# Prompt expert phase: one combined expert-row gather replaced by separate gathers of the two expert tables, with their own ring semaphores

A Trainium2 kernel in raw Bass, reviewed for correctness before it was run.

## The reference

~~~python
import jax
import jax.numpy as jnp
from jax import lax
import numpy as np
D_MODEL = 1024
BATCH = 1
SEQ = 1024
DEPTH = 1
DEC_BATCH = 8
DEC_SEQ = 16
PAST_LEN = 256
CHUNK = 64
EPS = 1e-6
NEG_INF = -1e30
N_HEADS_A = 8
N_KV_A = 2
GROUP_A = N_HEADS_A // N_KV_A
HEAD_DIM_A = 64
WINDOW = 128
WIN_CHUNKS = WINDOW // CHUNK
BAND = (WIN_CHUNKS + 1) * CHUNK
N_HEADS_B = 4
DK_B = 128
DV_B = 256
Q_A = N_HEADS_A * HEAD_DIM_A
KV_A = N_KV_A * HEAD_DIM_A
Q_B = N_HEADS_B * DK_B
V_B = N_HEADS_B * DV_B
D_IN = Q_A + 2 * KV_A + 2 * Q_B + 2 * V_B + 2 * D_MODEL
SPLITS = (Q_A,
          Q_A + KV_A,
          Q_A + 2 * KV_A,
          Q_A + 2 * KV_A + Q_B,
          Q_A + 2 * KV_A + 2 * Q_B,
          Q_A + 2 * KV_A + 2 * Q_B + V_B,
          Q_A + 2 * KV_A + 2 * Q_B + 2 * V_B)
N_KEYS = 128
N_EXPERTS = N_KEYS * N_KEYS
PEER_HEADS = 8
PEER_QDIM = 256
PEER_HALF = PEER_QDIM // 2
PEER_TOPK = 16
PEER_BLOCK = 128
kernel_name = 'streaming_swa_retention_peer_step'
def rmsnorm(x, g):
    xf = x.astype(jnp.float32)
    y = xf * lax.rsqrt(jnp.mean(xf * xf, axis=-1, keepdims=True) + EPS)
    return y.astype(x.dtype) * g
def alibi_slopes():
    return 2.0 ** (-8.0 * jnp.arange(1, N_HEADS_A + 1, dtype=jnp.float32) / N_HEADS_A)
def retention_log_decay():
    return jnp.log1p(-(2.0 ** (-5.0 - jnp.arange(N_HEADS_B, dtype=jnp.float32))))
def project(h, w_in, b_gate):
    lead = h.shape[:-1]
    z = h @ w_in
    qa, ka, va, qb, kb, vb, rg, bg = jnp.split(z, SPLITS, axis=-1)
    ga, gb = jnp.split(bg + b_gate, 2, axis=-1)
    qa = qa.reshape(*lead, N_KV_A, GROUP_A, HEAD_DIM_A)
    ka = ka.reshape(*lead, N_KV_A, HEAD_DIM_A)
    va = va.reshape(*lead, N_KV_A, HEAD_DIM_A)
    qb = qb.reshape(*lead, N_HEADS_B, DK_B)
    kb = kb.reshape(*lead, N_HEADS_B, DK_B) * (DK_B ** -0.5)
    vb = vb.reshape(*lead, N_HEADS_B, DV_B)
    rg = rg.reshape(*lead, N_HEADS_B, DV_B)
    return qa, ka, va, qb, kb, vb, rg, ga, gb
def swa_attend(q, k, v, q_pos, k_pos, k_valid, sinks):
    s = jnp.einsum('...qkgd,...skd->...kgqs', q, k).astype(jnp.float32) * (HEAD_DIM_A ** -0.5)
    qp = q_pos[..., :, None]
    kp = k_pos[..., None, :]
    dist = jnp.abs(qp - kp).astype(jnp.float32)
    slopes = alibi_slopes().reshape(N_KV_A, GROUP_A, 1, 1)
    s = s - slopes * dist[..., None, None, :, :]
    qc = qp // CHUNK
    kc = kp // CHUNK
    allowed = k_valid[..., None, :] & (kc <= qc) & (kc >= qc - WIN_CHUNKS)
    s = jnp.where(allowed[..., None, None, :, :], s, NEG_INF)
    sink = sinks.astype(jnp.float32).reshape(N_KV_A, GROUP_A, 1, 1)
    m = jnp.maximum(jnp.max(s, axis=-1, keepdims=True), sink)
    p = jnp.exp(s - m)
    denom = jnp.sum(p, axis=-1, keepdims=True) + jnp.exp(sink - m)
    p = (p / denom).astype(v.dtype)
    return jnp.einsum('...kgqs,...skd->...qkgd', p, v)
def swa_prompt(qa, ka, va, sinks):
    b, s_len = ka.shape[:2]
    n_c = s_len // CHUNK
    q = qa.reshape(b, n_c, CHUNK, N_KV_A, GROUP_A, HEAD_DIM_A)
    pad = ((0, 0), (WIN_CHUNKS * CHUNK, 0), (0, 0), (0, 0))
    kp = jnp.pad(ka, pad).reshape(b, n_c + WIN_CHUNKS, CHUNK, N_KV_A, HEAD_DIM_A)
    vp = jnp.pad(va, pad).reshape(b, n_c + WIN_CHUNKS, CHUNK, N_KV_A, HEAD_DIM_A)
    k_band = jnp.concatenate([kp[:, j:j + n_c] for j in range(WIN_CHUNKS + 1)], axis=2)
    v_band = jnp.concatenate([vp[:, j:j + n_c] for j in range(WIN_CHUNKS + 1)], axis=2)
    q_pos = jnp.arange(s_len, dtype=jnp.int32).reshape(n_c, CHUNK)
    k_pos = (jnp.arange(n_c, dtype=jnp.int32)[:, None] - WIN_CHUNKS) * CHUNK + jnp.arange(BAND, dtype=jnp.int32)[None, :]
    o = swa_attend(q, k_band, v_band, q_pos, k_pos, k_pos >= 0, sinks)
    return o.reshape(b, s_len, Q_A), ka[:, s_len - WINDOW:], va[:, s_len - WINDOW:]
def swa_sample(qa, ka, va, cache_k, cache_v, sinks):
    b, n_new = ka.shape[:2]
    k_all = jnp.concatenate([cache_k.astype(ka.dtype), ka], axis=1)
    v_all = jnp.concatenate([cache_v.astype(va.dtype), va], axis=1)
    q_pos = PAST_LEN + jnp.arange(n_new, dtype=jnp.int32)
    k_pos = jnp.concatenate([PAST_LEN - WINDOW + jnp.arange(WINDOW, dtype=jnp.int32), q_pos])
    o = swa_attend(qa, k_all, v_all, q_pos, k_pos, k_pos >= 0, sinks)
    return o.reshape(b, n_new, Q_A), k_all[:, n_new:], v_all[:, n_new:]
def retention_chunk(q, k, v, state):
    n_len = q.shape[1]
    lg = retention_log_decay()
    n = jnp.arange(n_len, dtype=jnp.float32)
    diff = n[:, None] - n[None, :]
    intra = jnp.where(diff >= 0, jnp.exp(jnp.maximum(diff, 0.0) * lg[:, None, None]), 0.0)
    qf = q.astype(jnp.float32)
    kf = k.astype(jnp.float32)
    vf = v.astype(jnp.float32)
    st = state.astype(jnp.float32)
    scores = jnp.einsum('blhd,bmhd->bhlm', qf, kf) * intra
    o = jnp.einsum('bhlm,bmhv->blhv', scores, vf)
    o = o + jnp.einsum('blhd,bhdv->blhv', qf, st) * jnp.exp((n[:, None] + 1.0) * lg)[None, :, :, None]
    k_dec = kf * jnp.exp((n_len - 1.0 - n)[:, None] * lg)[None, :, :, None]
    new_state = jnp.exp(n_len * lg)[None, :, None, None] * st + jnp.einsum('blhd,blhv->bhdv', k_dec, vf)
    return o, new_state
def retention_prompt(qb, kb, vb):
    b, s_len = qb.shape[:2]
    n_c = s_len // CHUNK
    def to_chunks(a):
        return jnp.swapaxes(a.reshape(b, n_c, CHUNK, *a.shape[2:]), 0, 1)
    def step(carry, inp):
        qi, ki, vi = inp
        o, carry = retention_chunk(qi, ki, vi, carry)
        return carry, o
    s0 = jnp.zeros((b, N_HEADS_B, DK_B, DV_B), jnp.float32)
    s_fin, o = lax.scan(step, s0, (to_chunks(qb), to_chunks(kb), to_chunks(vb)))
    return jnp.swapaxes(o, 0, 1).reshape(b, s_len, N_HEADS_B, DV_B), s_fin
def retention_output(o, rg):
    mu = jnp.mean(o, axis=-1, keepdims=True)
    var = jnp.mean(jnp.square(o - mu), axis=-1, keepdims=True)
    on = ((o - mu) * lax.rsqrt(var + EPS)).astype(rg.dtype)
    y = on * jax.nn.silu(rg)
    return y.reshape(*y.shape[:-2], V_B)
def merge_branches(oa, ob, ga, gb, w_branch_a, w_branch_b, w_out):
    mix = jax.nn.sigmoid(ga) * (oa @ w_branch_a) + jax.nn.sigmoid(gb) * (ob @ w_branch_b)
    return mix @ w_out
def peer_ffn(h, w_q, sub_k1, sub_k2, expert_u, expert_v):
    lead = h.shape[:-1]
    ht = h.reshape(-1, D_MODEL)
    n_tok = ht.shape[0]
    n_blk = -(-n_tok // PEER_BLOCK)
    ht = jnp.pad(ht, ((0, n_blk * PEER_BLOCK - n_tok), (0, 0)))
    q = (ht @ w_q).reshape(-1, PEER_HEADS, PEER_QDIM)
    s1 = jnp.einsum('thd,nd->thn', q[..., :PEER_HALF], sub_k1).astype(jnp.float32)
    s2 = jnp.einsum('thd,nd->thn', q[..., PEER_HALF:], sub_k2).astype(jnp.float32)
    v1, i1 = lax.top_k(s1, PEER_TOPK)
    v2, i2 = lax.top_k(s2, PEER_TOPK)
    cand = (v1[..., :, None] + v2[..., None, :]).reshape(-1, PEER_HEADS, PEER_TOPK * PEER_TOPK)
    cidx = (i1[..., :, None] * N_KEYS + i2[..., None, :]).reshape(-1, PEER_HEADS, PEER_TOPK * PEER_TOPK)
    best, pos = lax.top_k(cand, PEER_TOPK)
    idx = jnp.take_along_axis(cidx, pos, axis=-1)
    gate = jax.nn.softmax(best, axis=-1).astype(h.dtype)
    def expert_block(args):
        hb, ib, gb = args
        u = jnp.take(expert_u, ib, axis=0)
        act = jax.nn.gelu(jnp.einsum('td,tkd->tk', hb, u))
        vrows = jnp.take(expert_v, ib, axis=0)
        return jnp.einsum('tk,tkd->td', gb * act, vrows)
    y = lax.map(expert_block, (ht.reshape(n_blk, PEER_BLOCK, D_MODEL),
                               idx.reshape(n_blk, PEER_BLOCK, PEER_HEADS * PEER_TOPK),
                               gate.reshape(n_blk, PEER_BLOCK, PEER_HEADS * PEER_TOPK)))
    return y.reshape(-1, D_MODEL)[:n_tok].reshape(*lead, D_MODEL)
def setup_inputs(seed: int = 0) -> dict:
    key = jax.random.key(seed)
    ks = jax.random.split(key, 20)
    f32 = jnp.float32
    def nrm(k, shape, scale):
        return jax.random.normal(k, shape, f32) * scale
    return {
        'x_prompt': nrm(ks[0], (BATCH, SEQ, D_MODEL), 1.0),
        'x_sample': nrm(ks[1], (DEC_BATCH, DEC_SEQ, D_MODEL), 1.0),
        'cache_swa_k': nrm(ks[2], (DEPTH, DEC_BATCH, WINDOW, N_KV_A, HEAD_DIM_A), 1.0),
        'cache_swa_v': nrm(ks[3], (DEPTH, DEC_BATCH, WINDOW, N_KV_A, HEAD_DIM_A), 1.0),
        'state_ret': nrm(ks[4], (DEPTH, DEC_BATCH, N_HEADS_B, DK_B, DV_B), 0.5),
        'norm_mix': 1.0 + nrm(ks[5], (DEPTH, D_MODEL), 0.01),
        'w_in': nrm(ks[6], (DEPTH, D_MODEL, D_IN), D_MODEL ** -0.5),
        'b_gate': nrm(ks[7], (DEPTH, 2 * D_MODEL), 0.02),
        'attn_sinks': nrm(ks[8], (DEPTH, N_HEADS_A), 0.5),
        'w_branch_a': nrm(ks[9], (DEPTH, Q_A, D_MODEL), Q_A ** -0.5),
        'w_branch_b': nrm(ks[10], (DEPTH, V_B, D_MODEL), V_B ** -0.5),
        'w_out': nrm(ks[11], (DEPTH, D_MODEL, D_MODEL), D_MODEL ** -0.5),
        'norm_ffn': 1.0 + nrm(ks[12], (DEPTH, D_MODEL), 0.01),
        'peer_w_q': nrm(ks[13], (DEPTH, D_MODEL, PEER_HEADS * PEER_QDIM), D_MODEL ** -0.5),
        'peer_sub_k1': nrm(ks[14], (DEPTH, N_KEYS, PEER_HALF), PEER_HALF ** -0.5),
        'peer_sub_k2': nrm(ks[15], (DEPTH, N_KEYS, PEER_HALF), PEER_HALF ** -0.5),
        'peer_u': nrm(ks[16], (DEPTH, N_EXPERTS, D_MODEL), D_MODEL ** -0.5),
        'peer_v': nrm(ks[17], (DEPTH, N_EXPERTS, D_MODEL), PEER_HEADS ** -0.5),
        'norm_final': 1.0 + nrm(ks[18], (D_MODEL,), 0.01),
    }
def reference(x_prompt, x_sample, cache_swa_k, cache_swa_v, state_ret,
              norm_mix, w_in, b_gate, attn_sinks, w_branch_a, w_branch_b, w_out,
              norm_ffn, peer_w_q, peer_sub_k1, peer_sub_k2, peer_u, peer_v, norm_final):
    xp = x_prompt
    xs = x_sample
    kp_rows, vp_rows, sp_fin, ks_rows, vs_rows, ss_fin = [], [], [], [], [], []
    for l in range(DEPTH):
        h = rmsnorm(xp, norm_mix[l])
        qa, ka, va, qb, kb, vb, rg, ga, gb = project(h, w_in[l], b_gate[l])
        oa, k_new, v_new = swa_prompt(qa, ka, va, attn_sinks[l])
        ob, s_new = retention_prompt(qb, kb, vb)
        ob = retention_output(ob, rg)
        xp = xp + merge_branches(oa, ob, ga, gb, w_branch_a[l], w_branch_b[l], w_out[l])
        xp = xp + peer_ffn(rmsnorm(xp, norm_ffn[l]), peer_w_q[l], peer_sub_k1[l], peer_sub_k2[l], peer_u[l], peer_v[l])
        kp_rows.append(k_new)
        vp_rows.append(v_new)
        sp_fin.append(s_new)
        h = rmsnorm(xs, norm_mix[l])
        qa, ka, va, qb, kb, vb, rg, ga, gb = project(h, w_in[l], b_gate[l])
        oa, k_new, v_new = swa_sample(qa, ka, va, cache_swa_k[l], cache_swa_v[l], attn_sinks[l])
        ob, s_new = retention_chunk(qb, kb, vb, state_ret[l])
        ob = retention_output(ob, rg)
        xs = xs + merge_branches(oa, ob, ga, gb, w_branch_a[l], w_branch_b[l], w_out[l])
        xs = xs + peer_ffn(rmsnorm(xs, norm_ffn[l]), peer_w_q[l], peer_sub_k1[l], peer_sub_k2[l], peer_u[l], peer_v[l])
        ks_rows.append(k_new)
        vs_rows.append(v_new)
        ss_fin.append(s_new)
    y_prompt = rmsnorm(xp, norm_final)
    y_sample = rmsnorm(xs, norm_final)
    return (y_prompt, y_sample,
            jnp.stack(kp_rows), jnp.stack(vp_rows), jnp.stack(sp_fin),
            jnp.stack(ks_rows), jnp.stack(vs_rows), jnp.stack(ss_fin))
_drawn_inputs = setup_inputs
def setup_inputs(seed=0):
    import zlib
    import numpy as np
    out = dict(_drawn_inputs(seed))
    spreads = {}
    factors = {'norm_mix': 3.317,
     'b_gate': 5.9,
     'attn_sinks': 33.064,
     'norm_ffn': 12.088,
     'norm_final': 33.398}
    for name, (base, spread) in spreads.items():
        noise = np.random.default_rng([zlib.crc32(name.encode()), seed]).standard_normal(out[name].shape)
        drawn = base * np.exp(spread * noise) if base else spread * noise
        out[name] = jnp.asarray(drawn.astype(out[name].dtype))
    for name, factor in factors.items():
        out[name] = (out[name] * factor).astype(out[name].dtype)
    return out
~~~

## The kernel before

This version passed the check below.

Parts that the change does not touch are left out, as marked.

~~~python
import math
from contextlib import ExitStack
import concourse.bass as bass
import numpy as np
from concourse import mybir
P = 128
D = 1024
KT = D // P
SEQ, DEC_B, DEC_S = 1024, 8, 16
NB = 1 + SEQ // P
CHUNK, WINDOW, EPS, NEG = 64, 128, 1e-6, -1e30
HA, KV, GRP, HD = 8, 2, 4, 64
HB, DK, DV = 4, 128, 256
QA, KA, VA, QB, KB, VB, RG, GA, GB, D_IN = (0, 512, 640, 768, 1280, 1792, 2816, 3840, 4864, 5888)
WT = 16
WC = D_IN // WT
NKEY, PH, TOPK = 128, 8, 16
NEXP = NKEY * NKEY
NK = PH * TOPK
RING = 16
LOW = -3.0e38
LOG_DECAY = [math.log1p(-(2.0 ** (-5.0 - h))) for h in range(HB)]
f32 = mybir.dt.float32
u32 = mybir.dt.uint32
ALU = mybir.AluOpType
ACT = mybir.ActivationFunctionType
AX = mybir.AxisListType
def shape_tables():
    q = np.arange(P)[:, None].astype(np.float64)
    slopes = 2.0 ** -(np.arange(HA) + 1.0)
    k = np.arange(2 * P)[None, :]
    dist = np.abs(P + q - k)
    seen = ((q < CHUNK) & (k < 3 * CHUNK)) | ((q >= CHUNK) & (k >= CHUNK))
    alibi = np.where(seen[:, None, :], -slopes[None, :, None] * dist[:, None, :], NEG)
    row = np.arange(P)
    ks = np.arange(WINDOW + DEC_S)[None, :]
    alibi_s = -slopes[row // DEC_S][:, None] * np.abs(WINDOW + (row % DEC_S)[:, None] - ks)
    lg = np.array(LOG_DECAY)
    m, n = np.arange(P)[:, None], np.arange(P)[None, :]
    intra = np.stack([np.where(n >= m, np.exp((n - m) * g), 0.0) for g in lg], 1) * DK ** -0.5
    same = (m // DEC_S) == (n // DEC_S)
    intra_s = intra * same[:, None, :]
    into = np.exp((np.arange(P) + 1.0)[None, :] * lg[:, None])
    into_s = np.exp((np.arange(P) % DEC_S + 1.0)[None, :] * lg[:, None])
    out = np.exp((P - 1.0 - np.arange(P))[:, None] * lg[None, :]) * DK ** -0.5
    out_s = np.exp((DEC_S - 1.0 - np.arange(P) % DEC_S)[:, None] * lg[None, :]) * DK ** -0.5
    out_s = out_s[:, None, :] * (np.arange(P)[:, None, None] // DEC_S == np.arange(DEC_B)[None, :, None])
    t = {
        "ident": np.eye(P), "alibi": alibi, "alibi_s": alibi_s, "intra": intra, "intra_s": intra_s,
        "into": np.broadcast_to(into[None], (P, HB, P)), "into_s": np.broadcast_to(into_s[None], (P, HB, P)),
        "out_dec": out, "out_dec_s": out_s, "iota16": np.broadcast_to(np.arange(TOPK)[None, :], (P, TOPK)),
    }
    return {n: np.ascontiguousarray(a.reshape(P, -1).astype(np.float32)) for n, a in t.items()}
class Steps:
    def __init__(self, eng, sem, base=0):
# ... lines 56 to 61 left out
DVE_B = 2
DVE_C = 15
STEPS_C = 1 + (NB - 1) * DVE_B
def trunk_kernel(nc, t, o):
    V, S, G, T = nc.vector, nc.scalar, nc.gpsimd, nc.tensor
    ctx = ExitStack()
    with ctx:
        def sb(stack, name, shape, dt=f32):
            return stack.enter_context(nc.sbuf_tensor(name, shape, dt))
        def sem(name):
            return ctx.enter_context(nc.semaphore(name))
        def dram(name, shape, dt=f32):
            return nc.dram_tensor(name, shape, dt, kind="Internal").ap()
# ... lines 75 to 79 left out
        ps = ctx.enter_context(nc.psum_tensor("ps", [P, 8, 512], f32))
        ident = sb(ctx, "ident", [P, P])
        s_const = sem("s_const")
        def bank(b, n=1):
            return ps[:, b:b + n, :].rearrange("p b n -> p (b n)")
        def rows(ap, blk):
            return ap[bass.ds(blk * P, P), :] if not isinstance(blk, int) else ap[blk * P:(blk + 1) * P, :]
        s_xt, s_x, s_g, s_kv = sem("s_xt"), sem("s_x"), sem("s_g"), sem("s_kv")
        s_w = [sem(f"s_w{i}") for i in range(2)]
# ... lines 89 to 92 left out
        AB = 8
# ... lines 94 to 96 left out
        Z = sb(first, "Z0", [P, D_IN])
# ... lines 98 to 168 left out
        with first as b_:
# ... lines 170 to 173 left out
            HO = sb(b_, "HO_s", [P, D])
# ... lines 175 to 268 left out
            def dve_softmax(v, blk, width, sinks, step):
                pr = Pr[:, :, 0:width]
                v.wait_ge(s["sm_s"], blk + 1)
                V.tensor_reduce(mx[:], pr, op=ALU.max, axis=AX.X).then_inc(s["sm_m"], 1)
                v.wait_ge(s["sm_m"], blk + 1)
                V.tensor_tensor(mx[:], mx[:], sinks, ALU.max).then_inc(s["sm_mx"], 1)
# ... lines 275 to 327 left out
            with nc.Block() as block:
# ... lines 329 to 430 left out
                def _(v):
# ... lines 432 to 439 left out
                    v.wait_ge(s_samp, 64)
                    diag = bass.AP(tensor=qm[:].tensor, offset=qm[:].offset,
                                   ap=[list(qm[:].ap[0]), [DEC_B * P, HB], [P + DEC_S, DEC_B], [1, DEC_S]])
                    V.tensor_tensor(diag, bank(1).rearrange("p (h b n) -> p h b n", h=HB, b=DEC_B),
                                    into_s[:].rearrange("p h (b n) -> p h b n", b=DEC_B), ALU.mult).then_inc(s_qm, 1)
# ... lines 445 to 474 left out
        s_cw, s_cgate = sem("c_weights"), sem("c_carry")
        s_ring = [sem(f"d_ring{i}") for i in range(RING)]
        UG = NK // PH
        ORDER = [("u", 0)] + [x for g in range(1, PH) for x in (("u", g), ("v", g - 1))] + [("v", PH - 1)]
        USES = 2 * NK // RING
        def search_buffers(stack, tag):
            return [sb(stack, n + tag, [P] + shape, dt) for n, shape, dt in (
                ("kt", [2, NKEY], f32), ("io", [TOPK], f32), ("H", [D], f32), ("hT", [KT, P], f32), ("SC", [16, NKEY], f32),
                ("VV", [16, TOPK], f32), ("II", [16, TOPK], u32), ("IF", [16, TOPK], f32), ("CA", [PH, TOPK * TOPK], f32),
                ("BV", [PH, TOPK], f32), ("BP", [PH, TOPK], u32), ("AU", [2, NK], u32), ("AF", [2, NK], f32),
                ("I12", [2, NK], f32), ("IX", [NK], u32), ("GT", [PH, TOPK], f32), ("GS", [PH], f32), ("IXD", [NK], u32),
                ("GD", [NK], f32), ("DOT", [NK], f32), ("GE", [NK], f32), ("WG", [NK], f32), ("nf", [D], f32), ("m4", [4], f32))]
        def load_search(sp):
# ... lines 488 to 537 left out
        def pool_gathers(g, blk):
            g.wait_ge(d["ixd"], blk + 1)
            g.sem_inc(d["pool"], 1)
            for n in range(2 * NK):
# ... lines 542 to 548 left out
                k = grp * UG + n % UG
                gather = g.indirect_dma_start(ring[:, n % RING, :], None, t["peer_u"] if kind == "u" else t["peer_v"],
                                              bass.IndirectOffsetOnAxis(ap=IXD[:, k:k + 1], axis=0))
                gather.then_inc(s_ring[n % RING], 16)
        def carry(v):
            v.sem_inc(s_cgate, 1)
# ... lines 555 to 566 left out
        PARTS = 20
        def dve_keys(part, v, blk, step):
# ... lines 569 to 616 left out
            elif part in (14, 17):
                step.did(V.tensor_reduce(I12[:, (part - 14) // 3, :], oh, op=ALU.add, axis=AX.X))
            elif part == 18:
                V.scalar_tensor_tensor(I12[:, 0, :], I12[:, 0, :], float(NKEY), I12[:, 1, :], ALU.mult, ALU.add).then_inc(c["idxf"], 1)
                v.wait_ge(c["idxf"], blk + 1)
                V.tensor_copy(IX[:], I12[:, 0, :]).then_inc(c["idx"], 1)
            elif part == 19:
                v.wait_ge(c["ge"], blk + 1)
                V.tensor_reduce(GS[:], GT[:], op=ALU.add, axis=AX.X).then_inc(c["gsum"], 1)
                v.wait_ge(c["gsum"], blk + 1)
                V.reciprocal(GS[:], GS[:]).then_inc(c["gr"], 1)
# ... lines 628 to 634 left out
        def dve_hand_over_places(v, blk):
            v.wait_ge(c["idx"], blk + 1)
            V.tensor_copy(IXD[:, 0:NK - UG], IX[:, 0:NK - UG]).then_inc(d["ixd"], 1)
        def dve_hand_over_last_places(v):
            V.tensor_copy(IXD[:, NK - UG:], IX[:, NK - UG:]).then_inc(d["ixl"], 1)
        FIRST_PART = 7
        def dve_experts(v, blk, more):
# ... lines 642 to 645 left out
            for n in range(2 * NK):
# ... lines 647 to 659 left out
                if more and n == 2 * NK - UG // 2:
                    dve_hand_over_places(v, blk + 1)
                row = ring[:, n % RING, :]
                v.wait_ge(s_ring[n % RING], USES * 16 * blk + 16 * (n // RING + 1))
                if kind == "u":
                    V.tensor_tensor_reduce(out=row, in0=row, in1=H2[:], scale=1.0, scalar=0.0, op0=ALU.mult,
# ... lines 666 to 687 left out
        with ExitStack() as m:
            kt, io, H, hT, SC, VV, II, IF, CA, BV, BP, AU, AF, I12, IX, GT, GS, IXD, GD, DOT, GE, WG, nf, m4 = search_buffers(m, "_s")
            with ExitStack() as q_:
                wq = sb(q_, "wq_s", [P, KT, PH * 256])
                Q = sb(q_, "Q_s", [P, 16, P])
                qT = sb(q_, "qT_s", [P, 16, P])
            ring = sb(m, "ring_s", [P, RING, D])
            ACC = sb(m, "ACC_s", [P, 2, D])
            X1 = sb(m, "X1_s", [P, D])
            H2 = sb(m, "H2_s", [P, D])
            PB = NB - 1
# ... lines 699 to 702 left out
            GATES_AT, GELU_AT = 16, [24 + 11 * g for g in range(PH)]
            with nc.Block() as block:
                @block.sync
                def _(sp):
# ... lines 707 to 713 left out
                    for lo, hi in ((1, 4), (4, WT // 2)):
                        with sp.Fori(lo, hi) as i:
                            for p in range(2):
                                sp.wait_ge(s_mm, WT + PB * (2 * i + p - 1))
                                sp.dma_start(w[:, p].rearrange("p k c -> p (k c)"),
                                             t["w_in"][bass.ds((2 * i + p) * P, P), :]).then_inc(s_w[p], 16)
                        if lo == 1:
                            sp.wait_ge(c["sc"], 1)
# ... lines 722 to 784 left out
        with ExitStack() as b_:
# ... lines 786 to 788 left out
            HO = sb(b_, "HO", [P, D])
# ... lines 790 to 943 left out
                    g.wait_ge(s["x1st"], 16 * NB)
                    g.wait_ge(s["h2st"], 16 * NB)
                @block.tensor
                def _(pe):
                    pe_block(pe, 1, 1, False)
                    pe.wait_ge(s_wb, 16 * 5)
                    with pe.Fori(1, NB // 2) as pair:
                        for half in range(2):
                            pe_block(pe, 2 * pair + half, half, True)
                    pe_block(pe, NB - 1, 0, True)
                    pe_gated_transposes(pe, NB - 1)
                    pe_branches(pe, NB - 1)
                    pe_mix_transposes(pe, NB - 1)
                    pe_output(pe, NB - 1)
                @block.scalar
                def _(act):
                    act_block(act, 1, 1, False)
                    with act.Fori(1, NB // 2) as pair:
                        for half in range(2):
                            act_block(act, 2 * pair + half, half, True)
                    act_block(act, NB - 1, 0, True)
                    act_gate(act, NB - 1)
                    act_gated(act, NB - 1)
                    act_sigmoids(act, NB - 1)
                    act_mix(act, NB - 1)
                    act_norm2(act, NB - 1)
                @block.vector
                def _(v):
                    V.memset(kaT[:, 0], 0.0)
                    V.memset(va[:, 0], 0.0)
                    V.memset(alibi_c[:], NEG).then_inc(s["keep"], 1)
                    V.memset(st[:], 0.0).then_inc(s["stn"], 1)
                    v.wait_ge(s_tab, 16 * 7)
                    dve_block(v, 1, 1, False)
                    with v.Fori(1, NB // 2) as pair:
                        for half in range(2):
                            dve_block(v, 2 * pair + half, half, True)
                    dve_block(v, NB - 1, 0, True)
                    dve_gate(v, NB - 1)
                    dve_merge(v, NB - 1)
                    dve_residual(v, NB - 1)
                    dve_norm2(v, NB - 1)
        RS = 8
        GK = 2
        GR, DR = 8, 4
        e = {n: c[n] for n in "hld ht htc q qc qt qtc sc v1 scc hcp".split()}
        e |= {n: d[n] for n in "gelu gtc ixd ixl y ssq ms sq r yo yst x1 nf".split()}
        e |= {"dot": d["act"], "gdi": d["wgt"], "diag": d["accz"], "free": d["freed"], "h3": sem("e_h3")}
        BEFORE = {"hld": 16, "ht": 1, "htc": 1, "q": 4, "qc": 2, "qt": 1, "qtc": 2, "sc": 1, "v1": 2, "scc": 2, "hcp": 1, "gelu": PH,
                  "gtc": 2, "ixd": 1, "ixl": 1, "y": 1, "ssq": 1, "ms": 1, "sq": 1, "r": 1, "yo": 1, "yst": 16, "x1": 16, "nf": 16,
                  "dot": PH, "gdi": PH, "diag": 1 + GR, "free": RING + 2 * NK, "h3": 0, "ring": 16 * USES, "step": STEPS_C + DVE_C}
        KEYS_H, KEYS_Q, KEYS_T, KEYS_S = 0, 12, 48, 68
        HALVES = 25
        DVE_P = 20
        with ExitStack() as m:
            kt, io, H, hT, SC, VV, II, IF, CA, BV, BP, AU, AF, I12, IX, GT, GS, IXD, GD, DOT, GE, WG, nf, m4 = search_buffers(m, "_p")
            wq = sb(m, "wq", [P, KT, PH * 256])
            Q = sb(m, "Q", [P, 16, P])
            qT = sb(m, "qT", [P, 16, P])
            ring = sb(m, "ring", [P, RS, 2 * D])
            ACC = sb(m, "ACC", [P, D])
            X1 = sb(m, "X1", [P, D])
            H2 = sb(m, "H2", [P, D])
            H3 = sb(m, "H3", [P, D])
            gdi = sb(m, "gdi", [P, GR, P])
            dg = sb(m, "dg", [P, DR, P])
            def pe_keys_step(pe, blk, j):
                if j in range(KEYS_H, KEYS_H + KT):
                    k = j - KEYS_H
                    if k == 0:
                        pe.wait_ge(e["hld"], BEFORE["hld"] + 16 * blk)
                        pe.wait_ge(e["v1"], BEFORE["v1"] + 2 * (blk - 1))
                    mm = T.transpose(ps[:, k // 4, (k % 4) * P:(k % 4 + 1) * P], H[:, k * P:(k + 1) * P], ident[:])
                    if k == KT - 1:
                        mm.then_inc(e["ht"], 1)
                elif j in range(KEYS_Q, KEYS_Q + 4 * KT):
                    n, k = (j - KEYS_Q) // KT, (j - KEYS_Q) % KT
                    if n == k == 0:
                        pe.wait_ge(e["htc"], BEFORE["htc"] + blk)
                    mm = T.matmul(bank(2 + n), hT[:, k, :], wq[:, k, n * 512:(n + 1) * 512], start=(k == 0), stop=(k == KT - 1))
                    if n % 2 == 1 and k == KT - 1:
                        mm.then_inc(e["q"], 1)
                elif j in range(KEYS_T, KEYS_T + 16):
                    n = j - KEYS_T
                    if n % 8 == 0:
                        pe.wait_ge(e["qc"], BEFORE["qc"] + 2 * blk - 1 + n // 8)
                    mm = T.transpose(ps[:, n // 4, (n % 4) * P:(n % 4 + 1) * P], Q[:, n, :], ident[:])
                    if n % 8 == 7:
                        mm.then_inc(e["qt"], 1)
                elif j in range(KEYS_S, KEYS_S + 16):
                    n = j - KEYS_S
                    if n % 8 == 0:
                        pe.wait_ge(e["qtc"], BEFORE["qtc"] + 2 * blk - 1 + n // 8)
                    b = 4 + n // 4 if n < 8 else n // 4 - 2
                    mm = T.matmul(ps[:, b, (n % 4) * P:(n % 4 + 1) * P], qT[:, n, :], kt[:, n % 2, :], start=True, stop=True)
                    if n % 8 == 7:
                        mm.then_inc(e["sc"], 1)
            def pe_keys_alone(pe, blk):
                for j in range(KEYS_S + 16):
                    pe_keys_step(pe, blk, j)
            def pe_values(pe, blk, later):
                for k in range(NK):
                    if k == 0:
                        pe.wait_ge(e["y"], BEFORE["y"] + blk - 1)
                    pe.wait_ge(e["diag"], BEFORE["diag"] + NK * (blk - 1) + k + 1)
                    for n in range(2):
                        mm = T.matmul(bank(6 + n), dg[:, k % DR, :], ring[:, k % RS, D + n * 512:D + (n + 1) * 512],
                                      start=(k == 0), stop=(k == NK - 1))
                    mm.then_inc(e["free"], 1)
                    if later is not None:
                        pe_keys_step(pe, later, k)
            def act_hT(act, blk):
                act.wait_ge(e["ht"], BEFORE["ht"] + blk)
                S.activation(hT[:].rearrange("p k n -> p (k n)"), bank(0, 2), ACT.Copy).then_inc(e["htc"], 1)
            def act_q(act, blk, half):
                act.wait_ge(e["q"], BEFORE["q"] + 2 * blk - 1 + half)
                S.activation(Q[:, 8 * half:8 * half + 8].rearrange("p k n -> p (k n)"), bank(2 + 2 * half, 2), ACT.Copy).then_inc(e["qc"], 1)
            def act_qT(act, blk, half):
                act.wait_ge(e["qt"], BEFORE["qt"] + 2 * blk - 1 + half)
                S.activation(qT[:, 8 * half:8 * half + 8].rearrange("p k n -> p (k n)"), bank(2 * half, 2), ACT.Copy).then_inc(e["qtc"], 1)
            def act_scores(act, blk, half):
                act.wait_ge(e["sc"], BEFORE["sc"] + 2 * blk - 1 + half)
                act.wait_ge(e["scc"], BEFORE["scc"] + blk - 1)
                S.activation(SC[:, 8 * half:8 * half + 8].rearrange("p k n -> p (k n)"), bank(4 if half == 0 else 0, 2), ACT.Copy).then_inc(e["v1"], 1)
            def act_keys_alone(act, blk):
                act_hT(act, blk)
                for half in range(2):
                    act_q(act, blk, half)
                for half in range(2):
                    act_qT(act, blk, half)
                for half in range(2):
                    act_scores(act, blk, half)
            def act_gated_ident(act, blk, g):
                if g == 0:
                    act.wait_ge(e["gtc"], BEFORE["gtc"] + blk)
                act.wait_ge(e["diag"], BEFORE["diag"] + NK * (blk - 1) + (g + 1) * GK - GR)
                for k in range(g * GK, (g + 1) * GK):
                    S.activation(gdi[:, k % GR, :], ident[:], ACT.Copy, scale=GD[:, k:k + 1]).then_inc(e["gdi"], 1)
            def act_diagonals(act, blk, g):
                cols = slice(g * GK, (g + 1) * GK)
                act.wait_ge(e["dot"], BEFORE["dot"] + NK * (blk - 1) + (g + 1) * GK)
                S.activation(GE[:, cols], DOT[:, cols], ACT.Gelu_apprx_tanh).then_inc(e["gelu"], 1)
                for k in range(g * GK, (g + 1) * GK):
                    if k % GK == 0:
                        act.wait_ge(e["gdi"], BEFORE["gdi"] + NK * (blk - 1) + (g + 1) * GK)
                        act.wait_ge(e["gelu"], BEFORE["gelu"] + NK // GK * (blk - 1) + g + 1)
                        act.wait_ge(e["free"], BEFORE["free"] + NK * (blk - 1) + k + GK - DR)
                    S.activation(dg[:, k % DR, :], gdi[:, k % GR, :], ACT.Copy, scale=GE[:, k:k + 1]).then_inc(e["diag"], 1)
            def act_square(act, blk):
                act.wait_ge(e["y"], BEFORE["y"] + blk)
                S.activation(Q[:, 0:8].rearrange("p k n -> p (k n)"), ACC[:], ACT.Square, accum_out=m4[:, 0:1]).then_inc(e["ssq"], 1)
            def act_root(act, blk):
                act.wait_ge(e["ms"], BEFORE["ms"] + blk)
                S.activation(m4[:, 2:3], m4[:, 1:2], ACT.Sqrt).then_inc(e["sq"], 1)
            def act_values(act, blk, before, gates, later):
                for g in range(2):
                    act_gated_ident(act, blk, g)
                for g in range(NK // GK):
                    act_diagonals(act, blk, g)
                    if g + 2 < NK // GK:
                        act_gated_ident(act, blk, g + 2)
                    if before is not None and g == 2:
                        act_square(act, before)
                    if before is not None and g == 4:
                        act_root(act, before)
                    if gates is not None and g == 40:
                        act_gates(act, gates)
                    if later is not None:
                        if g == 6:
                            act_hT(act, later)
                        elif g in (15, 23):
                            act_q(act, later, (g - 15) // 8)
                        elif g in (29, 33):
                            act_qT(act, later, (g - 29) // 4)
                        elif g in (39, 43):
                            act_scores(act, later, (g - 39) // 4)
            def dve_half_max(vals, src, lo, half, n, step):
                for i in range(half * n, half * n + n):
                    q = V.max(vals[:, i, lo:lo + 8], src[:, i, :])
                step.did(q)
            def dve_half_places(pos, vals, src, lo, half, n):
                for i in range(half * n, half * n + n):
                    q = V.max_index(pos[:, i, lo:lo + 8], vals[:, i, lo:lo + 8], src[:, i, :])
                return q
            def dve_half_replace(vals, src, half, n, step):
                for i in range(half * n, half * n + n):
                    q = V.match_replace(src[:, i, :], vals[:, i, 0:8], src[:, i, :], LOW)
                step.did(q)
            def dve_search(part, v, blk, step):
                half = part % 2
                if part in (0, 1):
                    v.wait_ge(e["v1"], BEFORE["v1"] + 2 * blk - 1 + half)
                elif part in (11, 16):
                    v.wait_ge(c["cand"] if part == 11 else c["b2"], blk + 1)
                elif part == 10:
                    v.wait_ge(e["scc"], BEFORE["scc"] + blk)
                elif part == 17:
                    v.wait_ge(c["abf"], blk + 1)
                elif part != 24:
                    step.settle()
                if part < 16:
                    carry(v)
                oh = CA[:].rearrange("p h (k i) -> p (h k) i", i=TOPK)
                oh4 = CA[:].rearrange("p h (k i) -> p h k i", i=TOPK)
                if part in (0, 1, 6, 7):
                    dve_half_max(VV, SC, 0 if part < 2 else 8, half, 8, step)
                elif part in (2, 3):
                    step.did(dve_half_places(II, VV, SC, 0, half, 8))
                elif part in (4, 5):
                    dve_half_replace(VV, SC, half, 8, step)
                elif part == 8:
# ... lines 1155 to 1182 left out
                elif part in (19, 22):
                    step.did(V.tensor_reduce(I12[:, (part - 19) // 3, :], oh, op=ALU.add, axis=AX.X))
                elif part == 23:
                    V.scalar_tensor_tensor(I12[:, 0, :], I12[:, 0, :], float(NKEY), I12[:, 1, :], ALU.mult, ALU.add).then_inc(c["idxf"], 1)
                    v.wait_ge(c["idxf"], blk + 1)
                    V.tensor_copy(IX[:], I12[:, 0, :]).then_inc(c["idx"], 1)
                elif part == 24:
                    v.wait_ge(c["ge"], blk + 1)
                    V.tensor_reduce(GS[:], GT[:], op=ALU.add, axis=AX.X).then_inc(c["gsum"], 1)
                    v.wait_ge(c["gsum"], blk + 1)
                    V.reciprocal(GS[:], GS[:]).then_inc(c["gr"], 1)
                    v.wait_ge(c["gr"], blk + 1)
                    V.tensor_tensor(GT[:], GT[:], GS[:].unsqueeze(2).to_broadcast([P, PH, TOPK]), ALU.mult).then_inc(c["gate"], 1)
            def dve_hand_first(v, blk):
                v.wait_ge(c["idx"], blk + 1)
                V.tensor_copy(IXD[:, 0:NK - UG], IX[:, 0:NK - UG]).then_inc(e["ixd"], 1)
            def dve_hand_last(v, blk):
                V.tensor_copy(IXD[:, NK - UG:], IX[:, NK - UG:]).then_inc(e["ixl"], 1)
                v.wait_ge(e["h3"], BEFORE["h3"] + 16 * blk)
                V.tensor_copy(H2[:], H3[:]).then_inc(e["hcp"], 1)
# ... lines 1203 to 1216 left out
            def dve_values(v, blk, before, more):
# ... lines 1218 to 1220 left out
                for k in range(NK):
                    row = ring[:, k % RS, 0:D]
                    v.wait_ge(s_ring[k % RS], BEFORE["ring"] + 16 * (NK // RS) * (blk - 1) + 16 * (k // RS + 1))
                    V.tensor_tensor_reduce(out=row, in0=row, in1=H2[:], scale=1.0, scalar=0.0, op0=ALU.mult,
                                           op1=ALU.add, accum_out=DOT[:, k:k + 1]).then_inc(e["dot"], 1)
                    if before is not None:
                        if k == 1:
                            dve_sum(v, before)
                        elif k == 7:
                            dve_mean(v, before)
                        elif k == 13:
                            dve_out(v, before)
                    if more is not None:
                        if k % 4 == 3 and k // 4 < HALVES:
                            dve_search(k // 4, v, more, step)
                        if k == NK - UG - 1:
                            dve_hand_first(v, more)
                if more is not None:
                    assert step.n == DVE_P, step.n
                    v.wait_ge(e["gdi"], BEFORE["gdi"] + NK * blk)
                    v.wait_ge(e["dot"], BEFORE["dot"] + NK * blk)
                    dve_hand_last(v, more)
            with nc.Block() as block:
                @block.sync
                def _(sp):
                    sp.dma_start(H[:], rows(h2_d, 1)).then_inc(e["hld"], 16)
                    sp.dma_start(H3[:], rows(h2_d, 1)).then_inc(e["h3"], 16)
                    load_search(sp)
                    sp.dma_start(nf[:], t["norm_final"].to_broadcast([P, D])).then_inc(e["nf"], 16)
                    sp.dma_start(X1[:], rows(x1_d, 1)).then_inc(e["x1"], 16)
                    sp.wait_ge(e["ht"], BEFORE["ht"] + 1)
                    sp.dma_start(H[:], rows(h2_d, 2)).then_inc(e["hld"], 16)
                    def load_keys(blk):
                        sp.wait_ge(e["ht"], BEFORE["ht"] + blk - 1)
                        sp.dma_start(H[:], rows(h2_d, blk)).then_inc(e["hld"], 16)
                    def load_next(blk):
                        sp.wait_ge(e["hcp"], BEFORE["hcp"] + blk - 1)
                        sp.dma_start(H3[:], rows(h2_d, blk)).then_inc(e["h3"], 16)
                    def turn_over(blk):
                        sp.wait_ge(e["yo"], BEFORE["yo"] + blk)
                        sp.dma_start(rows(o["y"], blk), X1[:]).then_inc(e["yst"], 16)
                        sp.wait_ge(e["yst"], BEFORE["yst"] + 16 * blk)
                        sp.dma_start(X1[:], rows(x1_d, blk + 1)).then_inc(e["x1"], 16)
                    load_keys(3)
                    load_next(2)
                    with sp.Fori(2, NB - 2) as blk:
                        load_keys(blk + 2)
                        load_next(blk + 1)
                        turn_over(blk - 1)
                    load_next(NB - 1)
                    turn_over(NB - 3)
                    turn_over(NB - 2)
                    sp.wait_ge(e["yo"], BEFORE["yo"] + NB - 1)
                    sp.dma_start(rows(o["y"], NB - 1), X1[:]).then_inc(e["yst"], 16)
                    sp.wait_ge(e["yst"], BEFORE["yst"] + 16 * (NB - 1))
                @block.tensor
                def _(pe):
                    pe.wait_ge(s_cw, 32 * (KT + 3))
                    pe_keys_alone(pe, 1)
                    pe_keys_alone(pe, 2)
                    pe_values(pe, 1, 3)
                    with pe.Fori(2, NB - 2) as blk:
                        pe_values(pe, blk, blk + 2)
                    pe_values(pe, NB - 2, None)
                    pe_values(pe, NB - 1, None)
                @block.scalar
                def _(act):
                    act_keys_alone(act, 1)
                    act_gates(act, 1)
                    act_keys_alone(act, 2)
                    act_values(act, 1, None, 2, 3)
                    with act.Fori(2, NB - 2) as blk:
                        act_values(act, blk, blk - 1, blk + 1, blk + 2)
                    act_values(act, NB - 2, NB - 3, NB - 1, None)
                    act_values(act, NB - 1, NB - 2, None, None)
                    act_square(act, NB - 1)
                    act_root(act, NB - 1)
                @block.vector
                def _(v):
                    v.sem_inc(e["diag"], GR)
                    v.wait_ge(s_cw, 32 * (KT + 3))
                    v.wait_ge(e["nf"], BEFORE["nf"] + 16)
                    step = Steps(v, s_vstep, BEFORE["step"])
                    for part in range(HALVES):
                        dve_search(part, v, 1, step)
                    assert step.n == DVE_P, step.n
                    dve_hand_first(v, 1)
                    dve_hand_last(v, 1)
                    dve_values(v, 1, None, 2)
                    with v.Fori(2, NB - 2) as blk:
                        dve_values(v, blk, blk - 1, blk + 1)
                    dve_values(v, NB - 2, NB - 3, NB - 1)
                    dve_values(v, NB - 1, NB - 2, None)
                    dve_sum(v, NB - 1)
                    dve_mean(v, NB - 1)
                    dve_out(v, NB - 1)
                @block.gpsimd
                def _(g):
                    with g.Fori(1, NB) as blk:
                        g.wait_ge(e["ixd"], BEFORE["ixd"] + blk)
                        g.sem_inc(d["pool"], 1)
                        for n in range(NK):
                            if n % GK == 0:
                                g.wait_ge(e["free"], BEFORE["free"] + NK * (blk - 1) + n + GK - RS)
                                g.sem_inc(d["pool"], 1)
                            if n == NK - UG:
                                g.wait_ge(e["ixl"], BEFORE["ixl"] + blk)
                                g.sem_inc(d["pool"], 1)
                            g.indirect_dma_start(ring[:, n % RS, :], None, t["peer_uv"],
                                                 bass.IndirectOffsetOnAxis(ap=IXD[:, n:n + 1], axis=0)).then_inc(s_ring[n % RS], 16)
def kernel(**inputs):
    import concourse.bacc as bacc
    from concourse.bass_utils import run_bass_kernel_spmd
    i = {n: np.asarray(a) for n, a in inputs.items()}
    x = np.concatenate([i["x_sample"].reshape(P, D), i["x_prompt"].reshape(SEQ, D)], 0)
    pair = [h for j in range(GRP) for h in (j, GRP + j)]
    w_in = i["w_in"][0]
    w_in = np.concatenate([w_in[:, :HA * HD].reshape(D, HA, HD)[:, pair].reshape(D, HA * HD), w_in[:, HA * HD:]], 1)
    sinks = i["attn_sinks"][0]
    a = {
        "x": x, "x_t": x.T,
        "w_in": w_in.reshape(KT, P, WT, WC).transpose(2, 1, 0, 3).reshape(WT * P, KT * WC),
        "norm_mix": i["norm_mix"][0].reshape(KT, P).T,
        "b_gate": i["b_gate"], "norm_ffn": i["norm_ffn"], "norm_final": i["norm_final"].reshape(1, D),
        "sinks": sinks.reshape(1, HA), "sinks_rows": np.repeat(sinks, DEC_S).reshape(P, 1),
        "cache_kt": i["cache_swa_k"].reshape(DEC_B * WINDOW, P).T,
        "cache_k": i["cache_swa_k"].reshape(DEC_B * WINDOW, P), "cache_v": i["cache_swa_v"].reshape(DEC_B * WINDOW, P),
        "state": i["state_ret"].reshape(DEC_B * HB * DK, DV),
        "w_branch_a": i["w_branch_a"][0].reshape(HA, HD, D)[pair].reshape(HA * HD, D),
        "w_branch_b": i["w_branch_b"][0], "w_out": i["w_out"][0],
        "peer_w_q": i["peer_w_q"][0], "sub_k1t": i["peer_sub_k1"][0].T, "sub_k2t": i["peer_sub_k2"][0].T,
        "peer_u": i["peer_u"][0], "peer_v": i["peer_v"][0],
        "peer_uv": np.concatenate([i["peer_u"][0], i["peer_v"][0]], 1),
    } | shape_tables()
    outs = {"y": (NB * P, D), "kp": (WINDOW, P), "vp": (WINDOW, P), "sp": (HB * DK, DV),
            "kc": (DEC_B * WINDOW, P), "vc": (DEC_B * WINDOW, P), "ss": (DEC_B * HB * DK, DV)}
    nc = bacc.Bacc("TRN2", target_bir_lowering=False, num_devices=1)
    arrays, t, o = {}, {}, {}
    for n, v in a.items():
        arrays[f"in_{n}"] = np.ascontiguousarray(v)
        t[n] = nc.dram_tensor(f"in_{n}", v.shape, mybir.dt.from_np(v.dtype), kind="ExternalInput").ap()
    for n, shape in outs.items():
        o[n] = nc.dram_tensor(f"out_{n}", shape, f32, kind="ExternalOutput").ap()
    trunk_kernel(nc, t, o)
    r = run_bass_kernel_spmd(nc, [arrays], core_ids=[0]).results[0]
    g = {n: r[f"out_{n}"] for n in outs}
    return (g["y"][P:].reshape(1, SEQ, D), g["y"][:P].reshape(DEC_B, DEC_S, D),
            g["kp"].reshape(1, 1, WINDOW, KV, HD), g["vp"].reshape(1, 1, WINDOW, KV, HD), g["sp"].reshape(1, 1, HB, DK, DV),
            g["kc"].reshape(1, DEC_B, WINDOW, KV, HD), g["vc"].reshape(1, DEC_B, WINDOW, KV, HD), g["ss"].reshape(1, DEC_B, HB, DK, DV))
~~~

## The change

The prompt expert phase used to gather one concatenated row of both expert tables per place, from a `peer_uv` array that the host built. The change gathers straight from `peer_u` and `peer_v` into the two halves of the same ring slot, so the concatenated copy goes away. The eight ring semaphores that this phase left idle count the `peer_v` arrivals. TensorE waits on those itself, so VectorE can start its dot product as soon as the `peer_u` half has landed.

~~~diff
--- before.py
+++ after.py
@@ -1045,8 +1045,9 @@
                 for k in range(NK):
                     if k == 0:
                         pe.wait_ge(e["y"], BEFORE["y"] + blk - 1)
                     pe.wait_ge(e["diag"], BEFORE["diag"] + NK * (blk - 1) + k + 1)
+                    pe.wait_ge(s_ring[RS + k % RS], BEFORE["ring"] + 16 * (NK // RS) * (blk - 1) + 16 * (k // RS + 1))
                     for n in range(2):
                         mm = T.matmul(bank(6 + n), dg[:, k % DR, :], ring[:, k % RS, D + n * 512:D + (n + 1) * 512],
                                       start=(k == 0), stop=(k == NK - 1))
                     mm.then_inc(e["free"], 1)
@@ -1325,10 +1326,12 @@
                                 g.sem_inc(d["pool"], 1)
                             if n == NK - UG:
                                 g.wait_ge(e["ixl"], BEFORE["ixl"] + blk)
                                 g.sem_inc(d["pool"], 1)
-                            g.indirect_dma_start(ring[:, n % RS, :], None, t["peer_uv"],
+                            g.indirect_dma_start(ring[:, n % RS, 0:D], None, t["peer_u"],
                                                  bass.IndirectOffsetOnAxis(ap=IXD[:, n:n + 1], axis=0)).then_inc(s_ring[n % RS], 16)
+                            g.indirect_dma_start(ring[:, n % RS, D:], None, t["peer_v"],
+                                                 bass.IndirectOffsetOnAxis(ap=IXD[:, n:n + 1], axis=0)).then_inc(s_ring[RS + n % RS], 16)
 def kernel(**inputs):
     import concourse.bacc as bacc
     from concourse.bass_utils import run_bass_kernel_spmd
     i = {n: np.asarray(a) for n, a in inputs.items()}
@@ -1349,9 +1352,8 @@
         "w_branch_a": i["w_branch_a"][0].reshape(HA, HD, D)[pair].reshape(HA * HD, D),
         "w_branch_b": i["w_branch_b"][0], "w_out": i["w_out"][0],
         "peer_w_q": i["peer_w_q"][0], "sub_k1t": i["peer_sub_k1"][0].T, "sub_k2t": i["peer_sub_k2"][0].T,
         "peer_u": i["peer_u"][0], "peer_v": i["peer_v"][0],
-        "peer_uv": np.concatenate([i["peer_u"][0], i["peer_v"][0]], 1),
     } | shape_tables()
     outs = {"y": (NB * P, D), "kp": (WINDOW, P), "vp": (WINDOW, P), "sp": (HB * DK, DV),
             "kc": (DEC_B * WINDOW, P), "vc": (DEC_B * WINDOW, P), "ss": (DEC_B * HB * DK, DV)}
     nc = bacc.Bacc("TRN2", target_bir_lowering=False, num_devices=1)
~~~

## The check

The check is the build for the chip, then a run in the instruction-level simulator with its race detector on. The run must end, and the outputs must be finite and agree with the reference within bounds. The ways it can end:

A. it passes
B. a data race: two accesses to the same memory (SBUF, PSUM or DRAM) that nothing orders, a PSUM bank conflict among them
C. a semaphore race: a wait that different increments can meet, or an increment or clear that is not ordered with a wait and can change what the wait sees
D. deadlock or hang: instructions wait on each other for ever, whether the build finds the cycle, the simulator stops, or the run times out
E. NaN or inf turns up in an output or on the way
F. wrong values: finite, but they differ from the reference by more than the check allows
G. a read of memory that was never written or still holds another tile's data, or an access out of bounds
H. the build refuses the kernel: no space, an operand or instruction that the hardware rules do not allow, or a check of the builder such as low-precision accumulation
I. the chip stops the program with an error

## The review, before the run

**Semaphore counts.** `RING = 16` and `RS = 8`, so `s_ring[RS + n % RS]` uses indices 8 to 15, which exist. The sample phase raises each of the 16 semaphores `USES` = 16 times by 16, so all start this phase at 256, which is `BEFORE["ring"]`. Each block adds NK // RS = 16 arrivals per slot, or 256. The new PE wait for block 1, k = 0 is 256 + 0 + 16 = 272. For block 8, k = 127 it is 256 + 1792 + 256 = 2304, the final count. Safe.

**Mixed increments on one semaphore.** The next `peer_v` gather on a slot is issued only after `e["free"] >= BEFORE["free"] + NK * (blk - 1) + n + GK - RS`. That count is raised by the matmul behind PE's wait for the previous arrival, so one transfer per semaphore is in flight. The `peer_u` side is ordered too: its VectorE wait precedes `dot`, `gelu`, `diag` and `free`.

**Ring halves.** The u gather and the in-place `tensor_tensor_reduce` touch 0:D. The v gather and the matmuls touch D:2D. Reuse of both halves follows `free`. PE now waits directly for the v half, which it needs because `diag` proves only that u arrived.

**Shapes and space.** `ring[:, n % RS, 0:D]` and `D:` are [128, 1024], matching rows of `peer_u` and `peer_v`; the sample phase gathers these tables the same way. Up to 16 gathers are in flight, as there. No SBUF is added.

**Deadlock.** VectorE needs u only, and PE needs v and `diag`. Pool issues u then v of one place with nothing between, and `free` lags by the ring depth. No cycle.

**IXD, the index buffer.** Both gathers of place n read `IXD[:, n:n + 1]`, and VectorE overwrites IXD for the next block while the current block is running. In `dve_values`, `if k == NK - UG - 1: dve_hand_first(v, more)` fires at k = 111 and rewrites `IXD[:, 0:112]`. Before the change, VectorE had by then waited on `s_ring` for the combined gathers 0 to 111, the only readers of those columns. Those waits were what ordered the overwrite after the index reads.

Now the same waits count only the u gathers. The v gather of place 111 is issued on Pool after u gather 111 and signals `s_ring[15]`, which VectorE never waits on. `dve_hand_first` itself waits only on `c["idx"]`, VectorE's own count.

Other routes to VectorE do not reach place 111. Part 24 of the search at k = 99 waits on `c["ge"]`, which follows ScalarE's group 40 and so proves PE progress only to about place 79. Even if Pool issue order or queue order is credited, u 111 completing says nothing about v 111, which comes later.

`dve_hand_last` has the same gap. It rewrites `IXD[:, 112:]` after `e["gdi"]` and `e["dot"]` reach NK * blk. The last `gdi` needs `diag` 120 places into the block. Place 119's `dg` is in the batch that waited for `free` at 118 + 2 - 4 = 116, so v gathers 116 to 127 are not covered.

The window is also short in time. A 512 KiB v gather takes roughly 1.4 µs behind its u gather at the HBM rate, while the dot product takes about 1.2 µs, so the overwrite can come while v 111 is still outstanding. The Trainium skill's DMA page says transfers from one queue are not ordered by that queue and that the completion semaphore is the ordering available.

First exposure is `dve_values(v, 1, None, 2)` at k = 111. A fix would have VectorE wait for the v semaphores, or a suitable `free` count, before each hand-over.

**Numerics.** The arithmetic is unchanged. If the indices are read in time, the values agree.

**Least trusted:** the two IXD hand-overs against the v gathers' index reads.

Chances: A 0.17, B 0.75, C 0.02, D 0.02, E 0.00, F 0.02, G 0.01, H 0.01, I 0.00.

Forecast: B

## The result

The version failed with a data race.

~~~text
RaceCondition: Single-core race (core 0)
WRITE(IXD_p) without proper synchronization with prior op READ(IXD_p) that updates d_ring15 to 480, but this WRITE only waited on d_ring15 >= 464.
Prior Instruction I-13265 :  PL DMACopy out=[dt.float32@ring_set+15360:[[16384, 128], [1, 1024]]] in=[dt.float32@in_peer_v_set:[[1024, 16384], [1, 1024]], dt.uint32@IXD_p_set+111:[[128, 128], [1, 1]], R[Pool_last_index_13263]] queue=qPoolDynamic mode=Copy oob_is_err=True cce_op=AluOpType.bypass single_packet=False ant_dge_precooked=False  update:S[d_ring15]+=16
Current Instruction I-11019 : DVE TensorCopy wait:S[c_idx]>=3 out=[dt.uint32@IXD_p_set:[[128, 128], [1, 112]]] in=[dt.uint32@IX_p_set:[[128, 128], [1, 112]]]  update:S[d_ixd]++1
~~~

## The repair

A later version passed the same check. Against the failing version:

~~~diff
--- before.py
+++ after.py
@@ -1228,24 +1228,27 @@
                         if k == 1:
                             dve_sum(v, before)
                         elif k == 7:
                             dve_mean(v, before)
                         elif k == 13:
                             dve_out(v, before)
                     if more is not None:
                         if k % 4 == 3 and k // 4 < HALVES:
                             dve_search(k // 4, v, more, step)
-                        if k == NK - UG - 1:
+                        if k == NK - UG // 2 - 1:
+                            v.wait_ge(e["free"], BEFORE["free"] + NK * (blk - 1) + NK - UG)
                             dve_hand_first(v, more)
                 if more is not None:
                     assert step.n == DVE_P, step.n
                     v.wait_ge(e["gdi"], BEFORE["gdi"] + NK * blk)
                     v.wait_ge(e["dot"], BEFORE["dot"] + NK * blk)
+                    for n in range(RS):
+                        v.wait_ge(s_ring[RS + n], BEFORE["ring"] + 16 * (NK // RS) * blk)
                     dve_hand_last(v, more)
             with nc.Block() as block:
                 @block.sync
                 def _(sp):
                     sp.dma_start(H[:], rows(h2_d, 1)).then_inc(e["hld"], 16)
                     sp.dma_start(H3[:], rows(h2_d, 1)).then_inc(e["h3"], 16)
                     load_search(sp)
                     sp.dma_start(nf[:], t["norm_final"].to_broadcast([P, D])).then_inc(e["nf"], 16)
                     sp.dma_start(X1[:], rows(x1_d, 1)).then_inc(e["x1"], 16)
~~~

## Which parts matter

Each of these was run through the same check:

- only the part of the repair at lines 1237 to 1237 (from `if k == NK - UG - 1:`) of the failing version: failed with a data race, as before
- only the part of the repair at lines 1243 to 1243 (from `dve_hand_last(v, more)`) of the failing version: failed with a data race, as before

## Why

The change splits one gather per place into two, and both take their index from `IXD[:, n:n + 1]`. The u gather raises `s_ring[n % RS]` and the v gather raises `s_ring[RS + n % RS]`. VectorE still waits only on the first, while it is VectorE that overwrites `IXD` for the next block. The new PE wait orders the ring data before the matmuls. It does not itself order the index reads before VectorE's overwrite.

Before the change, VectorE waited for every combined gather of a block, so its program order put each hand-over after the index reads. With the split, VectorE waits for the u gathers alone.

The message can be counted out. `c_idx>=3` is `dve_hand_first(v, 2)`, whose wait is `blk + 1`. It runs in `dve_values(v, 1, None, 2)` at k = NK - UG - 1 = 111 and writes `IXD[:, 0:112]`. The reader has index column 111 and `in_peer_v`. Place 111 uses slot 111 % 8 = 7, hence ring semaphore 15, and is that slot's 14th arrival: 256 + 14 * 16 = 480. So both instructions belong to block 1.

The 464 also follows from the code. At k = 111 VectorE waited for u gather 111. Pool issued that gather after its `free` wait at n = 110, which asks for 110 + 2 - 8 = 104 places. PE therefore had finished place 103, for which it had waited on `s_ring[15]` at 256 + 13 * 16 = 464. That is as far as VectorE's knowledge of `s_ring[15]` goes. Nothing it waited for shows that the v gather of place 111 is complete, and the tool names it.

`dve_hand_last` has the same gap. Its u wait at k = 127 leads back to Pool's wait at n = 126, for 120 places. The `gdi` wait leads no further: ScalarE issues the last `gdi` after `act_diagonals` of group 61, which waited `free` for 122 + 2 - 4 = 120. Columns 112 and up are rewritten with the v gather of place 127 unproved.

The repair has two parts:

- **First hand-over.** It moves to k = NK - UG // 2 - 1 = 119 and waits for `free` at 112 places of the block. That means the matmuls of places 0 to 111 are done, and so their v gathers, exactly the columns rewritten.
- **Second hand-over.** The loop over `s_ring[RS + n]` waits for 256 + 256 * blk, all 16 arrivals of the block on each of the eight v semaphores.

Each part alone still failed with a data race, so both are needed. They cure the fault, since each ties the overwrite to completion counts of the gathers that read the index.

Inside the first part, the move and the wait were not run apart. By count, the u wait at k = 119 already leads back to Pool's wait at n = 118 for 112 places, so the explicit wait restates an order that the move brings. The wait kept at k = 111 would give the same order but hold VectorE until PE finished place 111. Either alone, together with the second part, is not run. The messages of the two partial runs are not shown, so which pair each tripped on is not known.

## On a chip

It could do harm: if a v gather read its index after the overwrite, it would fetch a `peer_v` row chosen for the next block, giving wrong values with no error. Whether the chip reads the index that late is not shown; the v gather is issued right behind the u gather that VectorE waits for, so the read may usually win. That nothing orders the two rests on the code and on the Trainium skill's page "DMA: Bandwidth & Descriptors", which gives the completion semaphore as the ordering to rely on.

## The review in hindsight

The review chose B and named the instruction pair that the tool reported, down to the semaphore: "The v gather of place 111 is issued on Pool after u gather 111 and signals `s_ring[15]`, which VectorE never waits on." The deciding step was to ask what the old combined wait had ordered besides the ring data, and to find the index reads.

Two counts were loose. For other routes it counted only the search's part 24, reaching "about place 79". The longer route was Pool's own `g.wait_ge(e["free"], ...)` at n = 110, which reaches place 103 and gives the tool's 464; the conclusion that no route reaches place 111 still held. For the second hand-over it said "v gathers 116 to 127 are not covered". ScalarE runs in order and issues the last `gdi` after group 61's wait for 120 places, so by this route the gap starts at 120.

Its timing argument shows only that the gather may still be outstanding, not that its index is still unread.

## What to carry to other kernels

When one DMA is split into two with separate semaphores, list every buffer the old completion wait protected, the index operand of an indirect DMA included. For each of those buffers, check that the engine that rewrites it can still be shown to follow each new transfer that reads or writes the columns it rewrites, here both for `IXD`. A new wait on the engine that consumes the data does not by itself order another engine's overwrite of the indices. Count how far the indirect routes reach at each overwrite; here they stopped short at both, and mending only one of the two still failed.
